# A change to a kernel

A Trainium2 kernel in Tile. Each change is traced through the code before it is run; then its result is given, and at the end why.

## The inputs

From the reference program:

~~~python
D_MODEL = 2048
BATCH = 1
SEQ = 512
DEPTH = 1
D_MIX = D_MODEL
ATT_WIDTH = D_MIX // 2
ATT_HEADS = 16
ATT_HEAD_DIM = ATT_WIDTH // ATT_HEADS
DILATED_PATTERNS = ((128, 1), (512, 4), (2048, 16))
GLA_WIDTH = D_MIX - ATT_WIDTH
GLA_HEADS = 4
GLA_KEY_WIDTH = GLA_WIDTH // 2
GLA_DK = GLA_KEY_WIDTH // GLA_HEADS
GLA_DV = GLA_WIDTH // GLA_HEADS
GLA_GATE_RANK = 16
GLA_GATE_NORM = 16.0
GLA_CHUNK = 64
REL_BUCKETS = 32
REL_MAX_DIST = 1024
EPS = 1e-6
NEG_INF = -1e30
PROJ_SIZES = (ATT_WIDTH, ATT_WIDTH, ATT_WIDTH, ATT_WIDTH,
              GLA_KEY_WIDTH, GLA_KEY_WIDTH, GLA_WIDTH, GLA_WIDTH,
              GLA_GATE_RANK, GLA_GATE_RANK)
PROJ_COLS = int(sum(PROJ_SIZES))
PROJ_SPLITS = [int(s) for s in np.cumsum(PROJ_SIZES)[:-1]]
kernel_name = "hybrid_dilated_attn_gla_block"
_drawn_inputs = setup_inputs
def setup_inputs(seed: int = 0) -> dict:
    key = jax.random.key(seed)
    ks = jax.random.split(key, 14)
    f32 = jnp.float32
    x = jax.random.normal(ks[0], (BATCH, SEQ, D_MODEL), f32)
    c = jax.random.normal(ks[1], (BATCH, D_MODEL), f32)
    w_cond = jax.random.normal(ks[2], (DEPTH, D_MODEL, 3 * D_MODEL), f32) * (0.5 * D_MODEL ** -0.5)
    b_cond = jax.random.normal(ks[3], (DEPTH, 3 * D_MODEL), f32) * 0.02
    w_in = jax.random.normal(ks[4], (DEPTH, D_MODEL, PROJ_COLS), f32) * (D_MODEL ** -0.5)
    gla_gate_up_fwd = jax.random.normal(ks[5], (DEPTH, GLA_GATE_RANK, GLA_KEY_WIDTH), f32) * (GLA_GATE_RANK ** -0.5)
    gla_gate_bias_fwd = jax.random.normal(ks[6], (DEPTH, GLA_KEY_WIDTH), f32) * 0.01
    gla_gate_up_bwd = jax.random.normal(ks[7], (DEPTH, GLA_GATE_RANK, GLA_KEY_WIDTH), f32) * (GLA_GATE_RANK ** -0.5)
    gla_gate_bias_bwd = jax.random.normal(ks[8], (DEPTH, GLA_KEY_WIDTH), f32) * 0.01
    gla_norm_gain = 1.0 + 0.02 * jax.random.normal(ks[9], (DEPTH, GLA_WIDTH), f32)
    rel_bias = jax.random.normal(ks[10], (REL_BUCKETS, ATT_HEADS), f32) * 0.5
    w_out = jax.random.normal(ks[11], (DEPTH, D_MIX, D_MODEL), f32) * (D_MIX ** -0.5)
    final_gain = 1.0 + 0.02 * jax.random.normal(ks[12], (D_MODEL,), f32)
    return {"x": x, "c": c, "w_cond": w_cond, "b_cond": b_cond, "w_in": w_in,
            "gla_gate_up_fwd": gla_gate_up_fwd, "gla_gate_bias_fwd": gla_gate_bias_fwd,
            "gla_gate_up_bwd": gla_gate_up_bwd, "gla_gate_bias_bwd": gla_gate_bias_bwd,
            "gla_norm_gain": gla_norm_gain, "rel_bias": rel_bias, "w_out": w_out,
            "final_gain": final_gain}
def setup_inputs(seed=0):
    import zlib
    import numpy as np
    out = dict(_drawn_inputs(seed))
    spreads = {}
    factors = {'b_cond': 3.817,
     'gla_gate_up_fwd': 3.991,
     'gla_gate_bias_fwd': 49.709,
     'gla_gate_up_bwd': 3.325,
     'gla_gate_bias_bwd': 42.043,
     'gla_norm_gain': 29.018,
     'rel_bias': 5.499,
     'final_gain': 8.358}
    for name, (base, spread) in spreads.items():
        noise = np.random.default_rng([zlib.crc32(name.encode()), seed]).standard_normal(out[name].shape)
        drawn = base * np.exp(spread * noise) if base else spread * noise
        out[name] = __import__('jax').numpy.asarray(drawn.astype(out[name].dtype))
    for name, factor in factors.items():
        out[name] = (out[name] * factor).astype(out[name].dtype)
    return out
~~~

## The kernel

This version passes the check below. Parts that the changes do not touch are left out, as marked.

~~~python
import heapq
from contextlib import ExitStack, nullcontext
import numpy as np
import concourse.bass as bass
import concourse.tile as tile
from concourse import mybir
from concourse._compat import with_exitstack
F32 = mybir.dt.float32
F32R = mybir.dt.float32r
I32 = mybir.dt.int32
AF = mybir.ActivationFunctionType
ALU = mybir.AluOpType
PSUM = bass.MemoryType.PSUM
DRAM = bass.MemoryType.DRAM
P = 128
S = 512
D = 2048
KT = D // P
# ... lines 19 to 23 left out
NREL = 2 * S - 1
# ... lines 25 to 28 left out
def _units():
# ... lines 30 to 36 left out
    return {
        "sa": (r(O_AV, 1024), 1),
        "sb": (r(O_GQ) + qk(0, 1), 1),
        "qk2": (qk(2, 3), 2),
        "qk4": (qk(4, 5), 2),
        "qk6": (qk(6, 7), 2),
        "lr": (r(O_LR, 32), 16),
        "gk": (r(O_GK), 2),
        "gv0": (r(O_GV), 2),
        "gv1": (r(O_GV + 512), 2),
        "ag0": (r(O_AG), 2),
        "ag1": (r(O_AG + 512), 2),
        "gg0": (r(O_GG), 2),
        "gg1": (r(O_GG + 512), 2),
# ... lines 51 to 60 left out
def _runs():
    bucket = _t5_bucket(np.arange(-(S - 1), S))
    seen, at = np.unique(bucket, return_index=True)
    seen = seen[np.argsort(at)]
    runs = []
    for j in range(2):
        cols = np.arange(512 * j, min(512 * j + 512, NREL))
        part = []
        for b, v in enumerate(seen):
            c = cols[bucket[cols] == v] - 512 * j
            if len(c):
                assert len(c) == c[-1] + 1 - c[0]
                if len(c) == 1 and part and part[-1][3]:
                    part[-1][1] = c[0] + 1
                else:
                    part.append([c[0], c[-1] + 1, b, len(c) == 1])
        k = len(part) // 2
        runs.append([[tuple(int(v) for v in r) for r in h] for h in (part[:k], part[k:])])
    return [int(v) for v in seen], runs
BUCKETS, RUNS = _runs()
NREL_B = len(BUCKETS)
E = mybir.EngineType
# ... lines 83 to 96 stand in the diff
    after = {n: [] for n in tasks}
    for n, t in tasks.items():
        for d in t[2]:
            after[d].append(n)
    at = {n: 0.0 for n in tasks}
    events = [(t, i, "", e) for i, (e, t) in enumerate(ready.items())]
    heapq.heapify(events)
    count = len(events)
    busy = dict(ready)
    waiting = {e: [n for n in tasks if tasks[n][0] == e and not left[n]] for e in ready}
    order = []
    while events:
        now, _, kind, x = heapq.heappop(events)
        if kind == "give":
            free[x] += 1
        if kind == "done":
            for n in after[x]:
                left[n] -= 1
                e = tasks[n][0]
                lat = 0.0 if tasks[x][0] == e else 0.9 if tasks[x][0] == "DMA" else 0.2
                at[n] = max(at[n], now + lat)
                if not left[n]:
                    waiting[e].append(n)
                    heapq.heappush(events, (at[n], count, "", e))
                    count += 1
        for e in ready:
            if busy[e] > now + 1e-6:
                continue
            for n in sorted(waiting[e], key=lambda n: -tasks[n][3]):
                _, dur, _, _, _, take, give = tasks[n]
                if at[n] > now + 1e-6 or (take and not free[take]):
# ... lines 128 to 132 left out
                order.append(n)
                new = [(busy[e], "", e), (busy[e], "done", n)]
                if give:
                    new.append((busy[e] + (1.5 if give == "raw" else 0.15), "give", give))
# ... lines 137 to 140 left out
    assert len(order) == len(tasks)
    return order
@with_exitstack
def block_kernel(ctx: ExitStack, tc: tile.TileContext, a: dict):
    nc = tc.nc
    cst = ctx.enter_context(tc.tile_pool(name="cst", bufs=1))
    hp = ctx.enter_context(tc.tile_pool(name="hp", bufs=2))
    wp = ctx.enter_context(tc.tile_pool(name="wp", bufs=3))
    b8 = ctx.enter_context(tc.tile_pool(name="b8", bufs=8))
    mid = ctx.enter_context(ExitStack())
    t2 = mid.enter_context(tc.tile_pool(name="t2", bufs=16))
    gp = mid.enter_context(tc.tile_pool(name="gp", bufs=2))
# ... lines 153 to 156 left out
    dp = ctx.enter_context(tc.tile_pool(name="dp", bufs=1, space=DRAM))
    ctx.enter_context(tc.manual_schedule(engines={E.PE}))
    def T2(name, dt=F32, parts=P):
        return t2.tile([parts, 512], dt, tag="t2", name=name)
    def B8(name, shape, dt=F32):
        return b8.tile([P] + shape, dt, tag="b8", name=name)
    def PJ(name):
        return pp.tile([P, 512], F32, tag="pj", bufs=5, name=name)
    def PA(name):
        return pp.tile([P, 512], F32, tag="pa", bufs=3, name=name)
    mm = nc.tensor.matmul
    tt = nc.vector.tensor_tensor
    stt = nc.vector.scalar_tensor_tensor
# ... lines 170 to 172 left out
    def three(ps, lh, ll, rh, rl, first, last, more=False):
        mm(ps, lh, rh, start=first, stop=False, skip_group_check=more)
        mm(ps, ll, rh, start=False, stop=False, skip_group_check=more)
        mm(ps, lh, rl, start=False, stop=last, skip_group_check=more)
    def const(name, shape, dt=F32):
        t = cst.tile(shape, dt, tag=name, name="c_" + name)
# ... lines 179 to 193 left out
    def RAW(name, shape):
        return wp.tile([P] + shape, F32, tag="raw", bufs=4, name=name)
    start_w = {}
    def start_load(st, k, n=1):
        raw = RAW(f"raw{st}{k}", [1024])
# ... lines 199 to 215 left out
    sel, ch, cl = (T2(n, F32R) for n in ("sel", "c_hi", "c_lo"))
    psw = PA("warm")
    pcs = [PJ(f"pc{j}") for j in range(4)]
    def warm(n):
        for _ in range(n):
            mm(psw, hot[:, :P], hot, start=True, stop=True)
    def spread(j, t, first):
        mm(pcs[j], sel[:, P * j:P * j + P], t, start=first, stop=not first)
    with tc.manual_schedule(engines=PLANNED):
# ... lines 225 to 237 left out
        act(sel[:4], cin[:, 512:], AF.Copy)
        tt(cl[:4], cin[:, :512], ch[:4].bitcast(F32), op=ALU.subtract)
        nc.vector.tensor_scalar(bcond[:, 16:32], bcond[:, 16:32], 1.0, None, op0=ALU.add)
# ... lines 241 to 246 left out
    def cond_sum(dst, w, with_, init):
        nc.vector.tensor_tensor_reduce(out=w, in0=w, in1=with_, op0=ALU.mult, op1=ALU.add,
                                       scale=1.0, scalar=init, accum_out=dst)
    grow = dp.tile([NH, 1024], F32, tag="grow", name="grow")
    rows = []
    def row_load():
        rows.extend(T2(f"bias{j}", parts=NH) for j in range(2))
        rows.append(T2("rel", parts=NH))
        nc.sync.dma_start(rows[2][:, :NREL_B], a["rel"])
        for j in range(2):
            nc.sync.dma_start(rows[j], a["row"][:, 512 * j:512 * j + 512])
    def row_part(j, i):
        t, rel, neg = rows[j], rows[2][:, :NREL_B], rows[2][:, NREL_B:2 * NREL_B]
        if (j, i) == (0, 0):
            act(neg, rel, AF.Copy, scale=-1.0)
        for lo, hi, b, single in RUNS[j][i]:
            if single:
                tt(t[:, lo:hi], t[:, lo:hi], rel[:, b:b + hi - lo], op=ALU.subtract)
            else:
                act(t[:, lo:hi], t[:, lo:hi], AF.Identity, bias=neg[:, b:b + 1])
        if i:
# ... lines 268 to 275 stand in the diff
    def fetch(i):
        if i < len(groups) and i not in raws:
# ... lines 278 to 304 stand in the diff
    def paced(dst, src, **how):
        with tc.issue_after(last["pool"]) if "pool" in last else nullcontext():
            move = nc.gpsimd.dma_start(dst, src, max_dma_last_dim=8192, **how).ins
        tc.add_manual_dep(move, last["hi"].name, mybir.DependencyInfo(
# ... lines 309 to 328 stand in the diff
        return [((q + 0.5) / n, x) for q, x in enumerate(r)]
    def split(i):
        split_hi(i)
        split_lo(i)
    def split_lo(i):
        if i in raws and i not in low:
            u, g = groups[i]
            raw = raws[i].rearrange("p k c -> p (k c)")
            hi, lo = wts[i]
            last["lo"] = tt(lo, raw, hi.bitcast(F32), op=ALU.subtract).ins
            low.add(i)
    def split_hi(i):
        if i < len(groups) and i not in wts:
# ... lines 342 to 347 stand in the diff
                dst = t[:, 0, :], t[:, 1, :]
            wts[i] = dst or (wp.tile([P, 1024], F32R, tag="whi", name=f"{u}{g}h"),
                             wp.tile([P, 1024], F32R, tag="wlo", name=f"{u}{g}l"))
            last["hi"] = act(wts[i][0], raw, AF.Copy).ins
    tasks = {}
    def task(name, eng, dur, deps, prio, fn, take=None, give=None):
        tasks[name] = (eng, dur, deps, prio, fn, take, give)
    x_of = lambda k: xt[k // 4][:, k % 4, :]
    spl, psb, vraw, vv, sqs = {}, {}, {}, {}, {}
    scale = cst.tile([P, KT], F32, tag="scale", name="scale")
    shift = cst.tile([P, KT], F32, tag="shift", name="shift")
    part = cst.tile([P, 3], F32, tag="part", name="part")
    ssum = T2("ssum")
    rstd = gp.tile([P, 512], F32, tag="g", name="rstd")
    rcol = cst.tile([P, 4], F32, tag="rcol", name="rcol")
    def sums(k, e):
        cb = cond_tiles[k, e]
        init = bcond[:, 16 + k:17 + k] if e == 0 else bcond[:, k:k + 1]
        dst = (shift if e else scale)[:, k:k + 1]
        if k == e == 0:
            to = [part[:, z:z + 1] for z in range(3)] + [dst]
            for z in range(4):
                c = slice(512 * z, 512 * z + 512)
# ... lines 371 to 373 left out
    def u_high(k):
        act(h_hi[:, k, :], x_of(k), AF.Copy, scale=scale[:, k:k + 1])
    def u_low(k):
        stt(h_lo[:, k, :], x_of(k), scale[:, k:k + 1], h_hi[:, k, :].bitcast(F32),
            op0=ALU.mult, op1=ALU.subtract)
    def square(k):
        sqs[k] = T2(f"sq{k}") if k else ssum
        act(sqs[k], x_of(k), AF.Square)
    def add_square(k):
        tt(ssum, ssum, sqs.pop(k), op=ALU.add)
    def sum_row():
        psb["row"] = PJ("pss")
        mm(psb["row"], ones, ssum, start=True, stop=True)
    def sum_col():
        psb["col"] = PJ("psc")
        for i in range(4):
            mm(psb["col"][:, i:i + 1], ssum[:, i * P:i * P + P], ones[:, 0:1], start=True, stop=True)
    def inv_rms(dst, src):
        act(dst, src, AF.Ln, bias=epst, scale=1.0 / D)
        act(dst, dst, AF.Exp, scale=-0.5)
    def scaled(k):
        stt(x_of(k), x_of(k), scale[:, k:k + 1], rstd, op0=ALU.mult, op1=ALU.mult)
    def h_high(k):
        act(h_hi[:, k, :], x_of(k), AF.Identity, bias=shift[:, k:k + 1])
    def h_low(k):
        stt(h_lo[:, k, :], x_of(k), shift[:, k:k + 1], h_hi[:, k, :].bitcast(F32),
            op0=ALU.add, op1=ALU.subtract)
    def w_high(st, k, c=slice(0, 1024)):
# ... lines 402 to 404 left out
    def w_low(st, k, c=slice(0, 1024)):
        hi, lo = spl[st, k]
        tt(lo[:, c], start_w[st, k][:, c], hi[:, c].bitcast(F32), op=ALU.subtract)
    def first_products(z, e):
        (wh, wl), hh, hl = spl["a", 0], h_hi[:, 0, :], h_lo[:, 0, :]
# ... lines 410 to 418 left out
        ps, (wh, wl), hh, hl = psb[st, j], spl[st, k], h_hi[:, k, :], h_lo[:, k, :]
# ... lines 420 to 428 left out
    def v_parts(j, g):
        src = vraw[j][:, 256 * g:256 * g + 256].rearrange("p (h e) -> p h e", h=4)
# ... lines 431 to 439 left out
        act(hi, src, AF.Copy, scale=r)
    def v_low(j, g):
        hi, lo, src, r = vps.pop((j, g))
        stt(lo, src, r, hi.bitcast(F32), op0=ALU.mult, op1=ALU.subtract)
    gla = {}
# ... lines 445 to 570 left out
    def attention(pairs):
# ... lines 572 to 578 left out
        def score(h, i):
            def go():
                if h % 8 == 0 and i == 0:
                    cat[h // 8] = B8(f"cat{h // 8}", [4, 512])
                if i == 1 and h != heads[-1]:
                    g_load(h + 1)
                qs, ks, kl, _ = stacks[h]
                q = slice(P * i, P * i + P)
                ps = PA(f"s{h}{i}")
                mm(ps, qs[:, q], ks, start=True, stop=False)
                mm(ps, qs[:, q], kl, start=False, stop=True)
                t = T2(f"p{h}{i}")
                st = sm.tile([P, 3], F32, tag="st", name=f"st{h}{i}", bufs=6)
                nc.vector.tensor_tensor_reduce(
                    out=t, in0=ps, in1=gt[h][:, P * i:P * i + 512], op0=ALU.add, op1=ALU.min,
                    scale=1.0, scalar=3e38, accum_out=st[:, 0:1])
                act(t, t, AF.Exp, bias=st[:, 0:1], scale=-1.0, accum_out=st[:, 1:2])
                nc.vector.reciprocal(st[:, 2:3], st[:, 1:2])
                if (h, i) in ((15, 2), (15, 3)):
                    act(t, t, AF.Copy, scale=st[:, 2:3])
                else:
                    last["pool"] = nc.gpsimd.tensor_scalar(t, t, st[:, 2:3], 1.0, op0=ALU.mult, op1=ALU.mult).ins
                pr_[h, i] = t
            return go
        def turn(h, i):
            def go():
                half, ii = divmod(i, 2)
                if ii == 0:
                    pt[h, half] = B8(f"pt{h}{half}", [2, 4, 256], F32R)
                t = pr_.pop((h, i))
                pk = PA(f"t{h}{i}")
                for kt in range(4):
                    nc.tensor.transpose(pk[:, kt * P:kt * P + P], t[:, kt * P:kt * P + P], ident)
                hi = pt[h, half][:, 0, :, P * ii:P * ii + P]
                lo = pt[h, half][:, 1, :, P * ii:P * ii + P]
                src = pk.rearrange("p (k q) -> p k q", k=4)
                act(hi, src, AF.Copy)
                tt(lo, src, hi.bitcast(F32), op=ALU.subtract)
            return go
        def values(h, half):
            def go():
                t = pt.pop((h, half))
                po = PA(f"o{h}{half}")
                for kt in range(4):
                    for w in range(2):
                        mm(po[:, :256], vv[h // 4][:, kt, h % 4, :], t[:, w, kt, :],
                           start=kt == 0 and w == 0, stop=kt == 3 and w == 1)
                oh = sm.tile([64, 256], F32, tag="oh", name=f"oh{h}{half}", bufs=1)
                act(oh, po[64:128, :256], AF.Copy)
                own = stacks[h][3]
                p = h // 2
                dst = cat[p // 4][own, p % 4, 256 - 256 * half:512 - 256 * half]
                tt(dst[:, ::-1], po[0:64, :256], oh, op=ALU.add)
# ... lines 632 to 646 left out
        at = [start + (q + 0.5) / len(items) * span for q in range(len(items))]
# ... lines 648 to 651 left out
    def gate_half(m, z):
        t = []
        def load():
            if m % 2 and (z or m < 12):
                t.append(two.tile([P, 1024], F32, tag="lh"[1 - z], name=f"rawg{m}{z}"))
# ... lines 657 to 661 left out
        def go():
            raw = t[0]
            with tc.issue_after(last["lo"]), tc.issue_after(masked[-1]) if masked else nullcontext():
                if z == 0:
                    cond_sum(gate0[:, m:m + 1], raw, crow[0], bcond[:, 32 + m:33 + m])
                else:
                    cond_sum(gate[:, m:m + 1], raw, crow[1], gate0[:, m:m + 1])
# ... lines 669 to 673 left out
    def shift_row():
# ... lines 675 to 682 left out
    def bias_half(m, z):
        t = []
        def load():
            t.append(two.tile([P, 1024], F32, tag="h", name=f"rawv{m}{z}") if z else RAW(f"rawv{m}{z}", [1024]))
            nc.sync.dma_start(t[0], a["wv"][m, z])
        def go():
            raw = t[0]
            with tc.issue_after(last["lo"]):
                if z == 0:
                    nc.vector.tensor_tensor_reduce(out=raw, in0=raw, in1=shb[0][:, :1024], op0=ALU.mult, op1=ALU.add,
                                                   scale=1.0, scalar=0.0, accum_out=vbias0[:, m:m + 1])
                else:
                    cond_sum(vbias[:, m:m + 1], raw, shb[0][:, 1024:], vbias0[:, m:m + 1])
# ... lines 696 to 698 left out
    def some_sums(name):
        r = [sum_work.pop(0) for _ in range(SUMS_IN.get(name, len(sum_work)))]
        n = len(r)
        loads = [(max(q - 0.8, 0.05) / n, x[0]) for q, x in enumerate(r)]
        return sorted(loads + [((q + 0.7) / n, x[1]) for q, x in enumerate(r)], key=lambda x: x[0])
    def gla_head(h):
        gq, gk = gla["q"][:, h, :], gla["k"][:, h, :]
        gv = gla[f"v{h // 2}"][:, :, 256 * (h % 2):256 * (h % 2) + 256]
        dirs = [dict(), dict()]
        pos = []
        def gates(d):
            def go():
# ... lines 711 to 722 left out
                rst = gla["rst"]
# ... lines 724 to 746 left out
        def turn(d):
            def go():
                n, x = f"{h}{d}", dirs[d]
                pk = PA("kt" + n)
                for j, c in enumerate(x["order"]):
                    nc.tensor.transpose(pk[:, j * P:j * P + P], x["ki"][:, c * P:c * P + P], ident)
                x["kit"] = T2("kit" + n)
                act(x["kit"][:, :384], pk[:, :384], AF.Copy)
            return go
        def states(d):
            def go():
                n, x = f"{h}{d}", dirs[d]
                sc, prev, x["stq"] = x["sc"], None, []
                pkv = [PA(f"kv{n}{j}") for j in range(2)]
                for j, c in enumerate(x["order"]):
                    o = 256 * (j % 2)
                    mm(pkv[j // 2][:, o:o + 256], x["kit"][:, j * P:j * P + P], gv[:, c, :],
                       start=True, stop=True)
                for j, c in enumerate(x["order"]):
                    o = 256 * (j % 2)
                    kv = pkv[j // 2][:, o:o + 256]
                    st = sm.tile([P, 256], F32, tag="stt", name=f"st{n}{j}", bufs=2)
                    if prev is None:
                        nc.vector.tensor_scalar(st, kv, sc[:, 2, c:c + 1], None, op0=ALU.mult)
                    else:
                        dc = sm.tile([P, 256], F32, tag="stt", name=f"dc{n}{j}", bufs=2)
                        nc.gpsimd.tensor_scalar(dc, prev, sc[:, 1, c:c + 1], 1.0,
                                                op0=ALU.mult, op1=ALU.mult)
                        stt(st, kv, sc[:, 2, c:c + 1], dc, op0=ALU.mult, op1=ALU.add)
                    prev = st
                    nx = c + 1 if d == 0 else c - 1
                    if j % 2 == 0:
                        sq2 = T2(f"sq{n}{j}")
                    act(sq2[:, o:o + 256], st, AF.Copy, scale=sc[:, 0, nx:nx + 1])
                    x["stq"].append((nx, sq2, o))
            return go
        def att():
            patt = []
            for d in range(2):
                pa = PA(f"att{h}{d}")
                for c in range(4):
                    cs = slice(c * P, c * P + P)
                    mm(pa[:, cs], dirs[d]["ki"][:, cs], dirs[d]["qi"][:, cs], start=True, stop=True)
                patt.append(pa)
            at = T2(f"at{h}")
            at3 = at.rearrange("p (n t) -> p n t", n=4)
            act(at, patt[1], AF.Copy)
            nc.vector.copy_predicated(at3, maskf.unsqueeze(1).to_broadcast([P, 4, P]),
                                      patt[0].rearrange("p (n t) -> p n t", n=4))
            masked.append(stt(at3, ident.unsqueeze(1).to_broadcast([P, 4, P]), 1.0, at3,
                              op0=ALU.add, op1=ALU.mult).ins)
            dirs[0]["at"] = at
        def outs(v):
            def go():
                po = PA(f"go{h}{v}")
                for c in range(4):
                    cs = slice(c * P, c * P + P)
                    terms = [(gv[:, c, v * P:v * P + P], dirs[0]["at"][:, cs])]
                    for d in range(2):
                        for nx, sq2, o in dirs[d]["stq"]:
                            if nx == c:
                                terms.append((sq2[:, o + v * P:o + v * P + P], dirs[d]["qi"][:, cs]))
                    for i, (l, r) in enumerate(terms):
                        mm(po[:, cs], l, r, start=i == 0, stop=i == len(terms) - 1)
                sq = T2(f"gsq{h}{v}")
                act(sq, po, AF.Square)
                pos.append((po, sq))
                if v == 1:
                    tt(sq, sq, pos[0][1], op=ALU.add)
            return go
        def norm():
            pn = PA(f"gn{h}")
            sq = pos[1][1]
            hi, lo = T2(f"gsh{h}", F32R), T2(f"gsl{h}", F32R)
            act(hi, sq, AF.Copy)
            tt(lo, sq, hi.bitcast(F32), op=ALU.subtract)
            mm(pn, onesr, hi, start=True, stop=False)
            mm(pn, onesr, lo, start=False, stop=True)
            r = T2(f"gr{h}")
            act(r, pn, AF.Ln, bias=epst, scale=1.0 / 256)
            act(r, r, AF.Exp, scale=-0.5)
            for v in range(2):
                m = 2 * h + v
                if m % 4 == 0:
# ... lines 831 to 839 stand in the diff
        with tc.high_priority(offset=20):
            go()
    spill = []
    def unit(name, natural, side=(), lr=None):
        side = sorted(spill + list(side) + block_sums(name), key=lambda x: x[0])
        spill[:] = [(at - 1, go) for at, go in side if at >= 1]
        side = [x for x in side if x[0] < 1]
        ps = [PJ(f"ps_{name}_{i}") for i in range(4)]
        pos, tick, ticks = 0, 0, 64
        for g in range(KT // 2):
            i0 = gi[name, g]
            split_hi(i0)
            split_hi(i0 + 1)
            for ahead in (2,) if name in SUMS_IN or name == "gg1" else (2, 3):
                fetch(i0 + ahead)
            split_lo(i0)
            hi, lo = wts[i0]
            for i in range(4):
                for kk in range(2):
                    k = 2 * g + kk
                    rh, rl = h_hi[:, k, :], h_lo[:, k, :]
                    if natural:
                        t = slice(i * P, i * P + P)
                        cw = slice(kk * 512, kk * 512 + 512)
                        three(ps[i], rh[:, t], rl[:, t], hi[:, cw], lo[:, cw], k == 0, k == KT - 1)
                    else:
                        c = slice(kk * 512 + i * P, kk * 512 + i * P + P)
                        three(ps[i], hi[:, c], lo[:, c], rh, rl, k == 0, k == KT - 1)
                    tick += 1
                    if tick % 8 == 2:
                        split_lo(i0 + 1)
                    while pos < len(side) and side[pos][0] * ticks <= tick:
                        urgent(side[pos][1])
                        pos += 1
                if lr is not None:
                    lr(4 * g + i)
        while pos < len(side):
            urgent(side[pos][1])
            pos += 1
        return ps
    def gate_evict(ps, catt, name, bias=None):
        for i in range(4):
            sg = T2(f"sg{name}{i}")
            act(sg, ps[i], AF.Silu)
            if bias is None:
                tt(catt[:, i, :], catt[:, i, :], sg, op=ALU.mult)
# ... lines 886 to 891 stand in the diff
    two = mid.enter_context(tc.tile_pool(name="two", bufs=1, reuse_waits="tile"))
    crow = {}
    def cond_half(z):
        crow[z] = two.tile([P, 1024], F32, tag="lh"[z], name=f"crow{z}")
        nc.sync.dma_start(crow[z], bass.AP(cond_row.tensor, cond_row.offset + 1024 * z, [[0, P], [1, 1024]]))
# ... lines 897 to 945 stand in the diff
    ps = unit("gg0", False, gla_head(3) + some_sums("gg0"))
    gate_evict(ps, cat[2], "g0")
    half = [slice(0, 256), slice(256, 512)]
    def part(z, c):
        return cat[z][:, :, half[c]]
    ops = {}
    def operand(name, tiles):
        ops[name] = [t.rearrange("p k (two c) -> p (k two) c", two=2) for t in tiles]
    def halves(name, z, src):
        hi, lo = (t[:, 4 * z:4 * z + 4, :] for t in ops[name])
        def go():
            act(hi, src, AF.Copy)
            tt(lo, src, hi.bitcast(F32), op=ALU.subtract)
        return go
    for n in ("A11", "S3"):
        operand(n, [B8(f"{n}{e}", [4, 512], F32R) for e in "hl"])
    def diff(z):
        d = gp.tile([P, 4, 256], F32, tag="g", name=f"diff{z}")
        tt(d, part(z, 0), part(z, 1), op=ALU.subtract)
        halves("S3", z, d)()
    def to_s1(z):
        tt(part(z, 1), part(2 + z, 1), part(z, 1), op=ALU.subtract)
    def to_s2(z):
        stt(part(z, 0), part(z, 1), -1.0, part(z, 0), op0=ALU.mult, op1=ALU.subtract)
    def to_s4(z):
        tt(part(z, 0), part(2 + z, 0), part(z, 0), op=ALU.add)
    side = [(0.05, halves("A11", 0, part(0, 0))), (0.2, halves("A11", 1, part(1, 0))),
            (0.35, lambda: diff(0)), (0.5, lambda: diff(1)),
            (0.65, lambda: to_s1(0)), (0.8, lambda: to_s2(0))]
    ps = unit("gg1", False, side + some_sums("gg1"))
    gate_evict(ps, cat[3], "g1")
# ... lines 977 to 979 left out
    op = ctx.enter_context(tc.tile_pool(name="op", bufs=1, reuse_waits="tile"))
    for e in "hl":
        t = hp.tile([P, KT, 512], F32R, tag="h", name="c_" + e)
        for z, n in enumerate(("S2", "A22", "S1", "S4")):
            ops.setdefault(n, []).append(
                t[:, 4 * z:4 * z + 4, :].rearrange("p k (two c) -> p (k two) c", two=2))
    gate_b = op.tile([P, 2048], F32, tag="gate", name="gate_b")
    def gate_row():
# ... lines 988 to 990 left out
        act(gt_[:KT, :P], pg[:KT, :P], AF.Copy)
        garow = dp.tile([KT, P], F32, tag="garow", name="garow")
        nc.sync.dma_start(garow, gt_[:KT, :P])
        nc.sync.dma_start(gate_b, bass.AP(garow.tensor, garow.offset, [[0, P], [1, D]]))
    def E_(name):
        return op.tile([P, 512], F32, tag="e", bufs=3, name=name)
# ... lines 997 to 999 left out
    def x_again(pair):
        def go():
            for y in range(2):
                t = B8(f"x{pair}{y}", [4, 512])
                for n in range(2):
                    i = 2 * y + n
                    nc.sync.dma_start(t[:, 2 * n:2 * n + 2, :].rearrange("p k c -> p (k c)"),
                                      a["x"][i * P:i * P + P, 1024 * pair:1024 * pair + 1024])
                    for z in range(2):
                        xo[i, 2 * pair + z] = t[:, 2 * n + z, :]
        return go
    def gain_rows(pair):
        def go():
            for j in (2 * pair, 2 * pair + 1):
                fgain[j] = op.tile([P, 512], F32, tag="fg", bufs=2, name=f"fgain{j}")
                nc.sync.dma_start(fgain[j], bass.AP(a["fgain"].tensor, a["fgain"].offset + 512 * j,
                                                    [[0, P], [1, 512]]))
# ... lines 1017 to 1029 left out
        tt(x_, t, x_, op=ALU.add)
# ... lines 1031 to 1050 left out
    def finish(i, j, s):
        r = inverse(i, j, s)
        rest = [z for z in range(4) if z != j]
        stt(xo[i, j], xo[i, j], r, fgain[j], op0=ALU.mult, op1=ALU.mult)
# ... lines 1055 to 1065 left out
        stt(xo[i, j], xo[i, j], r, fgain[j], op0=ALU.mult, op1=ALU.mult)
# ... lines 1067 to 1074 left out
    def product(pair, prod, ps, first, last, rows=(0, 1)):
        ah, al = ops[with_[prod]]
        for g in range(4):
            s = (pair * len(OUT_ORDER) + OUT_ORDER.index(prod)) * 4 + g
            i0 = gi["O", s]
            ahead = 0 in rows
# ... lines 1081 to 1088 left out
            wh, wl = wts[i0]
# ... lines 1090 to 1113 left out
    for pair, (l, r) in enumerate(OUT_PAIRS):
        end = pair == 1
        g1 = [PA(f"g1{pair}{n}") for n in range(2)]
        product(pair, "P1", g1, True, True)
        p1 = keep(f"p1{pair}", g1)
        gx = [PJ(f"gx{pair}{n}") for n in range(2)]
        product(pair, "P7", gx, True, True)
        p7 = keep(f"p7{pair}", gx)
# ... lines 1122 to 1132 left out
        g2 = [PJ(f"g2{pair}{n}") for n in range(2)]
# ... lines 1134 to 1136 left out
        g3 = [PJ(f"g3{pair}0"), PA(f"g3{pair}1")]
# ... lines 1138 to 1150 left out
def _constants():
    f = np.float32
    rel = np.arange(-(S - 1), S)
    mult = np.zeros(NREL)
# ... lines 1155 to 1159 left out
    rst = np.ones((P, 512), f)
# ... lines 1161 to 1165 left out
def _layout(x, c, w_cond, b_cond, w_in, gla_gate_up_fwd, gla_gate_bias_fwd, gla_gate_up_bwd,
# ... lines 1167 to 1184 left out
    up = np.zeros((4, 2, 16, 2, 512), np.float32)
# ... lines 1186 to 1212 left out
~~~

## The check

Each version is built for the chip and then run in the instruction-level simulator with its race detector on. The run must end, and the outputs must be finite and agree with the reference within bounds. A version can fail by a data race, a semaphore race, a deadlock, NaN or inf, wrong values, a read of memory that it has not written, or a refusal by the build. The simulator fills memory that was never written with NaN and refuses most reads of bytes that still belong to an earlier tile. Tile gives a tile its slot at its first write; tiles of one tag take their slots in the order in which the code first writes them, while other ready work may be reordered; a deadlock over slots is found when the kernel is built.

## Change 1, to the kernel above

~~~diff
--- before.py
+++ after.py
@@ -83,14 +83,15 @@
 PLANNED = {E.Pool, E.DVE, E.Activation, E.SP}
 ATT_AT = (0.17, 0.8, 0.04, 0.05, 0.05)
 GLA_AT = (0.01, 0.02, 0.33, 0.46, 0.46, 0.56, 0.64, 0.76, 0.76, 0.88)
-GLA_FIRST = 0.2
-SUMS_IN = {"qk6": 4, "gk": 4, "gv0": 9, "gv1": 3, "ag0": 7, "ag1": 8, "gg0": 9}
+GLA_FIRST = (0.42, 0.45, 0.6, 0.66, 0.75, 0.79, 0.84, 0.9, 0.92, 0.97)
+SUMS_IN = {"qk4": 5, "qk6": 5, "gk": 6, "ag0": 8, "ag1": 8, "gg0": 9}
 OUT_ORDER = ("P1", "P7", "P6", "P4", "P5", "P3", "P2")
 OUT_PAIRS = ((0, 1), (3, 2))
-OUT_WEIGHTS = {"P1": "11", "P7": "T3", "P6": "T2", "P4": "T4", "P5": "T1", "P3": "22", "P2": "21"}
-OUT_SUMS = {"T1": ("11", "12"), "T3": ("12", "22"), "T2": ("T1", "22"), "T4": ("T2", "21")}
+VAL_ORDER = ("P1", "P7", "P6", "P4", "P2", "P5", "P3")
+WEIGHTS = {"P1": "11", "P7": "T3", "P6": "T2", "P4": "T4", "P5": "T1", "P3": "22", "P2": "21"}
+BLOCK_SUMS = {"T3": ("12", "22"), "T2": ("T3", "11"), "T4": ("T2", "21"), "T1": ("11", "12")}
 OUT_DEEP = 6
-SUM_OPS_IN = {"qk2": 9, "qk4": 9, "qk6": 6, "gk": 6, "gv0": 4, "gv1": 5, "ag0": 7, "ag1": 7, "gg0": 6, "gg1": 5}
+SUM_OPS_IN = {"qk2": 11, "qk4": 11, "qk6": 10, "gk": 9, "V": 6, "ag0": 9, "ag1": 8, "gg0": 8, "gg1": 8}
 def _plan(tasks, free, ready):
     free = dict(free)
     left = {n: len(t[2]) for n, t in tasks.items()}
@@ -268,8 +269,9 @@
             nc.gpsimd.dma_start(grow[:, 512 * j:512 * j + 512], t)
     h_hi = hp.tile([P, KT, 512], F32R, tag="h", name="h_hi")
     h_lo = hp.tile([P, KT, 512], F32R, tag="h", name="h_lo")
-    order = ["qk2", "qk4", "qk6", "gk", "gv0", "gv1", "ag0", "ag1", "gg0", "gg1"]
-    groups = [(u, g) for u in order for g in range(KT // 2)]
+    groups = [(u, g) for u in ("qk2", "qk4", "qk6", "gk") for g in range(KT // 2)]
+    groups += [("V", s) for s in range(4 * len(VAL_ORDER))]
+    groups += [(u, g) for u in ("ag0", "ag1", "gg0", "gg1") for g in range(KT // 2)]
     groups += [("O", s) for s in range(2 * 4 * len(OUT_ORDER))]
     gi = {ug: i for i, ug in enumerate(groups)}
     raws, wts, low, last = {}, {}, set(), {}
@@ -278,27 +280,45 @@
             u, g = groups[i]
             if u == "O":
                 raws[i] = out_fetch(g)
+            elif u == "V":
+                raws[i] = val_fetch(g)
             else:
                 raws[i] = RAW(f"raw_{u}{g}", [2, 512])
                 nc.sync.dma_start(raws[i], a["w_" + u][g])
-    def out_block(pair, which, g):
-        l, r = OUT_PAIRS[pair]
-        j, z = {"11": (l, g), "21": (l, 4 + g), "12": (r, g), "22": (r, 4 + g)}[which]
-        return a[f"w_o{j}"][z]
-    def out_fetch(s):
-        pair, q = divmod(s, 4 * len(OUT_ORDER))
-        what, g = OUT_WEIGHTS[OUT_ORDER[q // 4]], q % 4
-        if s % 2 and s >= OUT_DEEP:
-            t = op.tile([P, 2, 512], F32, tag="raw", bufs=3, name=f"raw_O{s}")
-        else:
-            t = RAW(f"raw_O{s}", [2, 512])
-        if what in OUT_SUMS:
+    def block(pair, which, g):
+        z = 4 * (which[0] == "2") + g
+        if pair == "V":
+            return a["w_gv0" if which[1] == "1" else "w_gv1"][z]
+        return a[f"w_o{OUT_PAIRS[pair][which[1] == '2']}"][z]
+    def block_load(t, pair, what, g):
+        if what in BLOCK_SUMS:
             d = dsum[pair, what, g]
             nc.sync.dma_start(t.rearrange("p k c -> p (k c)"),
                               bass.AP(d.tensor, d.offset, [[1024, P], [1, 1024]]))
         else:
-            nc.sync.dma_start(t, out_block(pair, what, g))
+            nc.sync.dma_start(t, block(pair, what, g))
         return t
+    def out_tile(s, name):
+        if s % 2 and s >= OUT_DEEP:
+            return op.tile([P, 2, 512], F32, tag="raw", bufs=3, name=name)
+        return RAW(name, [2, 512])
+    second = {}
+    def out_fetch(s):
+        pair, q = divmod(s, 4 * len(OUT_ORDER))
+        what, g = WEIGHTS[OUT_ORDER[q // 4]], q % 4
+        t = out_tile(s, f"raw_O{s}")
+        if what == "T1":
+            block_load(t, pair, "11", g)
+            second[gi["O", s]] = block_load(out_tile(s + 1, f"raw_P{s}"), pair, "12", g)
+            return t
+        return block_load(t, pair, what, g)
+    def val_fetch(s):
+        what, g = WEIGHTS[VAL_ORDER[s // 4]], s % 4
+        if s % 3 and (s % 3 == 1 or s < 22):
+            t = two.tile([P, 2, 512], F32, tag=" hl"[s % 3], name=f"raw_V{s}")
+        else:
+            t = RAW(f"raw_V{s}", [2, 512])
+        return block_load(t, "V", what, g)
     dsum = {}
     def flat(t):
         return bass.AP(t.tensor, t.offset, [[2048, 64], [1, 2048]])
@@ -309,20 +329,26 @@
             mybir.DependencyClass.Sync, mybir.DependencyReason.DATA), reason="paced")
     def sum_start(pair, name, g):
         def go():
-            src = OUT_SUMS[name][0]
+            src = BLOCK_SUMS[name][0]
             dsum[pair, name, g] = t = dp.tile([64, 2048], F32, tag=f"{name}{pair}{g}", name=f"{name}{pair}{g}")
-            paced(t, flat(dsum[pair, src, g] if src in OUT_SUMS else out_block(pair, src, g)))
+            paced(t, flat(dsum[pair, src, g] if src in BLOCK_SUMS else block(pair, src, g)))
         return go
     def sum_add(pair, name, g):
         def go():
-            paced(dsum[pair, name, g], flat(out_block(pair, OUT_SUMS[name][1], g)), accum_op=ALU.add)
+            paced(dsum[pair, name, g], flat(block(pair, BLOCK_SUMS[name][1], g)), accum_op=ALU.add)
         return go
-    sum_ops = []
-    for s in range(13):
-        for lag, fn, name in ((0, sum_start, "T1"), (0, sum_start, "T3"), (1, sum_add, "T1"), (1, sum_add, "T3"),
-                              (2, sum_start, "T2"), (3, sum_add, "T2"), (4, sum_start, "T4"), (5, sum_add, "T4")):
-            if 0 <= s - lag < 8:
-                sum_ops.append(fn(*[((s - lag) // 4), name, (s - lag) % 4]))
+    def steps(keys, names):
+        r = []
+        for s in range(len(keys) + 5):
+            for lag, name in enumerate(names):
+                for fn, q in ((sum_start, s - 2 * lag), (sum_add, s - 2 * lag - 1)):
+                    if 0 <= q < len(keys):
+                        r.append(fn(keys[q][0], name, keys[q][1]))
+        return r
+    sum_ops = steps([("V", g) for g in range(4)], ("T3", "T2", "T4"))
+    for q, (fn, g) in enumerate((fn, g) for fn in (sum_start, sum_add) for g in range(4)):
+        sum_ops.insert(3 * q + 1, fn("V", "T1", g))
+    sum_ops += steps([(pair, g) for pair in range(2) for g in range(4)], ("T3", "T2", "T4"))
     def block_sums(name):
         n = SUM_OPS_IN[name]
         r = [sum_ops.pop(0) for _ in range(n)]
@@ -342,6 +368,8 @@
             fetch(i)
             u, g = groups[i]
             raw = raws[i].rearrange("p k c -> p (k c)")
+            if i in second:
+                tt(raw, raw, second[i].rearrange("p k c -> p (k c)"), op=ALU.add)
             dst = None
             if (u, g) == ("O", len(groups) - gi["O", 0] - 4):
                 t = b8.tile([P, 2, 1024], F32R, tag="b8", name="wlast")
@@ -831,9 +859,7 @@
                     cat[2 + m // 4] = B8(f"cat{2 + m // 4}", [4, 512])
                 stt(cat[2 + m // 4][:, m % 4, :], pos[v][0], ggain[:, m:m + 1], r,
                     op0=ALU.mult, op1=ALU.mult)
-        at = GLA_AT
-        if h == 0:
-            at = [GLA_FIRST + (1 - GLA_FIRST) * x for x in at]
+        at = GLA_AT if h else GLA_FIRST
         return list(zip(at, [gates(0), gates(1), turn(0), turn(1), states(0), states(1), att,
                              outs(0), outs(1), norm]))
     def urgent(go):
@@ -886,6 +912,40 @@
             else:
                 stt(catt[:, i, :], catt[:, i, :], bias[:, i:i + 1], sg, op0=ALU.add, op1=ALU.mult)
         lnexp()
+    s_rows = {(n, z): dp.tile([P, 1024], F32, tag=f"{n}{z}", name=f"{n}{z}")
+              for n in ("S3", "S1", "S2", "S4") for z in range(2)}
+    def h_part(h, th, kh, kp):
+        k = 8 * kh + 2 * kp
+        return h[:, k:k + 2, 256 * th:256 * th + 256].bitcast(F32)
+    def pair_tile(name):
+        t = T2(name)
+        return t, t.rearrange("p (k c) -> p k c", k=2)
+    def s_store(n, kp, t):
+        nc.sync.dma_start(s_rows[n, kp // 2][:, 512 * (kp % 2):512 * (kp % 2) + 512], t)
+    def minus_a21(n, th, kh, kp):
+        t, t3 = pair_tile(f"{n}{kp}")
+        e, e3 = pair_tile(f"{n}e{kp}")
+        tt(t3, h_part(h_hi, th, kh, kp), h_part(h_hi, 1, 0, kp), op=ALU.subtract)
+        tt(e3, h_part(h_lo, th, kh, kp), h_part(h_lo, 1, 0, kp), op=ALU.subtract)
+        tt(t, t, e, op=ALU.add)
+        s_store(n, kp, t)
+        return t3
+    def token_sums(kp):
+        def s3():
+            with tc.issue_after(last["lo"]):
+                minus_a21("S3", 0, 0, kp)
+        def rest():
+            with tc.issue_after(last["lo"]):
+                s1 = minus_a21("S1", 1, 1, kp)
+                t2, t23 = pair_tile(f"S2{kp}")
+                stt(t23, s1, -1.0, h_part(h_hi, 0, 0, kp), op0=ALU.mult, op1=ALU.subtract)
+                tt(t23, t23, h_part(h_lo, 0, 0, kp), op=ALU.subtract)
+                s_store("S2", kp, t2)
+                t4, t43 = pair_tile(f"S4{kp}")
+                tt(t43, t23, h_part(h_hi, 0, 1, kp), op=ALU.add)
+                tt(t43, t43, h_part(h_lo, 0, 1, kp), op=ALU.add)
+                s_store("S4", kp, t4)
+        return [(0.3, s3), (0.75, rest)]
     cond_row = dp.tile([1, 2048], F32, tag="cond_row", name="cond_row")
     nc.sync.dma_start(cond_row, sb[0:1, :])
     first.close()
@@ -897,49 +957,133 @@
     for p in range(2):
         qk_evict(p, psb["b", 4 + 2 * p], psb["b", 5 + 2 * p])
     for n, p in (("qk2", 0), ("qk4", 2), ("qk6", 4)):
-        ps = unit(n, False, attention((p, p + 1)) + ([(0.05, shift_row)] + some_sums(n) if p == 4 else []))
+        ps = unit(n, False, attention((p, p + 1)) + token_sums(p // 2)
+                  + ([(0.05, shift_row)] if p == 2 else []) + (some_sums(n) if p else []))
         for q in range(2):
             qk_evict(p + 2 + q, ps[2 * q], ps[2 * q + 1])
-    ps = unit("gk", False, attention((6, 7)) + [(0.5, lambda: cond_half(0))] + some_sums("gk"))
+    ps = unit("gk", False, attention((6, 7)) + token_sums(3) + some_sums("gk"))
     gla["k"] = B8("gkt", [4, 512])
     for i in range(4):
         act(gla["k"][:, i, :], ps[i], AF.Copy)
-    lrb = B8("lrb", [KT, 32])
-    nc.sync.dma_start(lrb, a["w_lr"][0])
-    lrs = B8("lrs", [KT, 2, 32], F32R)
-    act(lrs[:, :, 0, :], lrb, AF.Copy)
-    tt(lrs[:, :, 1, :], lrb, lrs[:, :, 0, :].bitcast(F32), op=ALU.subtract)
+    lrb = T2("lrb")
+    nc.sync.dma_start(lrb.rearrange("p (k c) -> p k c", k=KT), a["w_lr"][0])
+    lrs = gp.tile([P, KT, 2, 32], F32R, tag="g", name="lrs")
+    lrb3 = lrb.rearrange("p (k c) -> p k c", k=KT)
+    act(lrs[:, :, 0, :], lrb3, AF.Copy)
+    tt(lrs[:, :, 1, :], lrb3, lrs[:, :, 0, :].bitcast(F32), op=ALU.subtract)
     plr = PA("plr")
-    at_tick = {8 + 3 * k // 2: k for k in range(KT)}
-    def lr_tick(n):
-        if n in at_tick:
-            k = at_tick[n]
-            w = lrs[:, k, :, :].rearrange("p a b -> p (a b)")
-            mm(plr[:64], w, h_hi[:, k, :], start=k == 0, stop=False)
-            mm(plr[:64], w, h_lo[:, k, :], start=False, stop=k == KT - 1)
-    ps = unit("gv0", True, some_sums("gv0"), lr=lr_tick)
+    def low_rank(k):
+        w = lrs[:, k, :, :].rearrange("p a b -> p (a b)")
+        mm(plr[:64], w, h_hi[:, k, :], start=k == 0, stop=False)
+        mm(plr[:64], w, h_lo[:, k, :], start=False, stop=k == KT - 1)
+    lrt = T2("lrt", parts=32)
+    upr = []
+    def up_load():
+        upr.append(RAW("upr", [2, 512]))
+        nc.sync.dma_start(upr[0], a["up"])
+        gla["rst"] = T2("rst")
+        nc.scalar.dma_start(gla["rst"], a["rst"])
+    def up_split():
+        gla["up"] = gp.tile([P, 2, 512], F32R, tag="g", name="ups")
+        act(gla["up"], upr[0], AF.Copy)
+        tt(gla["up"][64:128], upr[0][64:128], gla["up"][64:128].bitcast(F32), op=ALU.subtract)
+    def lr_stack():
+        lrr = gp.tile([P, 512], F32R, tag="g", name="lrst")
+        act(lrt, plr[32:64], AF.Copy)
+        tt(lrt, plr[0:32], lrt, op=ALU.add)
+        for g in range(2):
+            act(lrr[64 * g:64 * g + 32], lrt, AF.Copy)
+            tt(lrr[64 * g + 32:64 * g + 64], lrt, lrr[0:32].bitcast(F32), op=ALU.subtract)
+        gla["lr"] = lrr
     gla["v0"] = B8("gv0", [4, 512])
-    for i in range(4):
-        act(gla["v0"][:, i, :], ps[i], AF.Copy)
-    lrt = T2("lrt", parts=32)
-    lrr = gp.tile([P, 512], F32R, tag="g", name="lrst")
-    act(lrt, plr[32:64], AF.Copy)
-    tt(lrt, plr[0:32], lrt, op=ALU.add)
-    for g in range(2):
-        act(lrr[64 * g:64 * g + 32], lrt, AF.Copy)
-        tt(lrr[64 * g + 32:64 * g + 64], lrt, lrr[0:32].bitcast(F32), op=ALU.subtract)
-    gla["lr"] = lrr
-    upr = RAW("upr", [2, 512])
-    nc.sync.dma_start(upr, a["up"])
-    gla["up"] = gp.tile([P, 2, 512], F32R, tag="g", name="ups")
-    act(gla["up"], upr, AF.Copy)
-    tt(gla["up"][64:128], upr[64:128], gla["up"][64:128].bitcast(F32), op=ALU.subtract)
-    gla["rst"] = T2("rst")
-    nc.scalar.dma_start(gla["rst"], a["rst"])
-    ps = unit("gv1", True, gla_head(0) + some_sums("gv1"))
-    gla["v1"] = B8("gv1", [4, 512])
-    for i in range(4):
-        act(gla["v1"][:, i, :], ps[i], AF.Copy)
+    def h_view(th, kh):
+        return lambda k, t: [h[:, 8 * kh + k, 256 * th + t.start:256 * th + t.stop] for h in (h_hi, h_lo)]
+    s_raw, s_split = {}, {}
+    def s_load(n, z):
+        def go():
+            s_raw[n, z] = RAW(f"raw{n}{z}", [1024])
+            nc.sync.dma_start(s_raw[n, z], s_rows[n, z])
+        return go
+    def s_parts(n, z):
+        def go():
+            t = s_split[n, z] = B8(f"v{n}{z}", [2, 1024], F32R)
+            act(t[:, 0, :], s_raw[n, z], AF.Copy)
+            tt(t[:, 1, :], s_raw[n, z], t[:, 0, :].bitcast(F32), op=ALU.subtract)
+        return go
+    def s_view(n):
+        def at(k, t):
+            c = slice(256 * (k % 4) + t.start, 256 * (k % 4) + t.stop)
+            return [s_split[n, k // 4][:, e, c] for e in range(2)]
+        return at
+    tokens = {"P1": h_view(0, 0), "P4": h_view(1, 1), "P2": h_view(0, 1),
+              "P7": s_view("S3"), "P6": s_view("S2"), "P5": s_view("S1"), "P3": s_view("S4")}
+    def values_unit(side):
+        n_groups = 4 * len(VAL_ORDER)
+        for p, n in enumerate(VAL_ORDER):
+            if n in ("P7", "P6", "P5", "P3"):
+                name = {"P7": "S3", "P6": "S2", "P5": "S1", "P3": "S4"}[n]
+                for z in range(2):
+                    q = 4 * p + 2 * z
+                    side.append((max(q - 5, 0.1) / n_groups, s_load(name, z)))
+                    side.append(((q - 1.9) / n_groups, s_parts(name, z)))
+        side = sorted([(x * 4 / 7, go) for x, go in spill] + side + block_sums("V"), key=lambda x: x[0])
+        spill[:] = [(at - 1, go) for at, go in side if at >= 1]
+        side = [x for x in side if x[0] < 1]
+        pos, tick, ticks = 0, 0, 4 * n_groups
+        v0, chains, p7 = gla["v0"], {}, []
+        first_of = {"P1": "g1", "P7": "gx", "P2": "g2", "P3": "g3"}
+        chain_of = {"P1": "g1", "P6": "g1", "P5": "g1", "P7": "gx", "P4": "gx", "P2": "g2", "P3": "g3"}
+        for p, n in enumerate(VAL_ORDER):
+            c_ = chain_of[n]
+            if n in first_of:
+                chains[c_] = [PJ(f"ps_gv_{n}{r}") for r in range(2)]
+            ps = chains[c_]
+            for g in range(4):
+                i0 = gi["V", 4 * p + g]
+                split_hi(i0)
+                split_hi(i0 + 1)
+                for ahead in (2, 3, 4, 5):
+                    fetch(i0 + ahead)
+                split_lo(i0)
+                wh, wl = wts[i0]
+                for r in range(2):
+                    for kk in range(2):
+                        k = 2 * g + kk
+                        ah, al = tokens[n](k, slice(P * r, P * r + P))
+                        cw = slice(512 * kk, 512 * kk + 512)
+                        three(ps[r], ah, al, wh[:, cw], wl[:, cw], n in first_of and k == 0, k == 7,
+                              n not in first_of)
+                        tick += 1
+                        if tick >= 10 and tick % 2 == 0 and tick < 42:
+                            low_rank((tick - 10) // 2)
+                        while pos < len(side) and side[pos][0] * ticks <= tick:
+                            urgent(side[pos][1])
+                            pos += 1
+                    if r == 0:
+                        split_lo(i0 + 1)
+            for r in range(2):
+                if n == "P1":
+                    act(v0[:, r, :], ps[r], AF.Copy)
+                elif n == "P7":
+                    p7.append(T2(f"p7{r}"))
+                    act(p7[r], ps[r], AF.Copy)
+                elif n == "P6":
+                    act(v0[:, 2 + r, :], ps[r], AF.Copy)
+                elif n == "P4":
+                    tt(v0[:, 2 + r, :], ps[r], v0[:, 2 + r, :], op=ALU.add)
+                elif n == "P2":
+                    tt(v0[:, r, :], ps[r], v0[:, r, :], op=ALU.add)
+                elif n == "P5":
+                    if r == 0:
+                        gla["v1"] = B8("gv1", [4, 512])
+                    act(gla["v1"][:, r, :], ps[r], AF.Copy)
+                    stt(gla["v1"][:, 2 + r, :], ps[r], -1.0, p7[r], op0=ALU.mult, op1=ALU.subtract)
+                else:
+                    tt(gla["v1"][:, r, :], ps[r], gla["v1"][:, r, :], op=ALU.subtract)
+        while pos < len(side):
+            urgent(side[pos][1])
+            pos += 1
+    values_unit([(0.1, up_load), (0.3, up_split), (0.385, lr_stack), (0.93, lambda: cond_half(0))] + gla_head(0))
     for j in range(2):
         ps = unit(f"ag{j}", False, gla_head(1 + j) + some_sums(f"ag{j}"))
         gate_evict(ps, cat[j], f"a{j}", vbias[:, 4 * j:4 * j + 4])
~~~

### Trace

1. Inventory in diff order.
 - Constants: `GLA_FIRST` becomes ten positions; `SUMS_IN`, `SUM_OPS_IN`, `VAL_ORDER`, `BLOCK_SUMS` change.
 - Groups: gv0 and gv1 (16 groups) become 28 "V" groups.
 - Fetches: `val_fetch` uses tags "raw", "h", "l"; output product P5 loads two blocks, and `split_hi` adds them.
 - DRAM sums: a new schedule, with T2 built from T3.
 - `gla_head`: positions only.
 - Token sums: T2 tiles, DRAM rows S1 to S4.
 - Units: `shift_row` and the sums start in qk4. `lrb` moves to T2, `lrs` to gp. `values_unit` uses PJ chains, B8 tiles `v{n}{z}`, and tiles `p7`.

2. Is every DRAM sum popped exactly once? V: `steps` over 4 keys gives 4*6=24, plus 8 T1 entries =32. Output: 8*6=48. Total 80; `SUM_OPS_IN` is 11+11+10+9+6+9+8+8+8=80. V's 32 end exactly with qk6 (11+11+10), before the first V fetch in gk. The output sums are all popped by gg1, whose furthest fetch is O1, a plain "11" block.

3. Are sources present in `steps`? At trip s, T3 starts key s and adds key s-1; T2 starts s-2, adds s-3; T4 starts s-4, adds s-5. T2 of key 0 starts at s=2 after T3's add at s=1. Last trip s=len+4 adds T4 of key len-1. The T1 inserts fall at 1,4,...,22, four starts then four adds. DRAM tiles carry dependencies, so the full completion is awaited, as the Trainium skill's DMA page asks of a copy that reads, or an accumulate that follows, another DMA's write.

4. Blocks. `block("V",...)`: "11" is w_gv0[g], "12" w_gv1[g], "21" w_gv0[4+g], "22" w_gv1[4+g]. Each group holds k=2z,2z+1, so `h_view`'s 8*kh+k with k=2g+kk matches. Output blocks equal the old table.

5. Is the algebra right? `minus_a21("S3",0,0)` = A11-A21. S1=A22-A21. S2=-S1-A11=A21-A22-A11. S4=S2+A12. Weights: T3=B12+B22, T2=T3+B11, T4=T2+B21, T1=B11+B12.
 - Token half 1, gv0: P1+P6+P7+P4. The B11 terms: A11+S2+A22=A21. B21: A22. B12: S2+S3+A22=0. B22: the same 0. Correct.
 - gv1 lower is -(P1+P6+P5)-P7. B12: -(S2+S1+S3)=A21, as S2+S1=-A11; B22: -(S2+S3)=A22; B11: -(A11+S2+S1)=0. Correct.
 - gv1 upper is P3-(P1+P6+P5). B12: A11; B22: S4-S2=A12; B11 cancels. Correct.
 - gv0 upper is P1+P2. Correct.
 The evictions follow this: g1 carries P1, then P6, then P5; gx carries P7 then P4, with `p7` copied before P4 adds to it.

6. PSUM chains. `three(..., n in first_of and k == 0, k == 7, n not in first_of)` starts each bank once; P6, P5 and P4 continue without a start. The skill's PSUM page says bits stay set after the last flag, and a synchronised read in the middle is allowed. Tile orders each evict against the next write of its tile. PJ has 5 slots: g1 2, gx 2, g2 takes the fifth and then a gx slot freed by P4's evict. Chain g3 follows P5's evict. No bank is shared. Each DVE evict reads one PSUM operand.

7. Stored S rows. `token_sums` gets kp 0,1,2 from p//2 and 3 in gk. Pair kp writes columns 512*(kp%2) of row kp//2, k-major with 256 tokens; `s_view` reads 256*(k%4) of tile k//4. All eight rows are full before `s_load` at 0.1/28, since `rest` sits at 0.75 of gk. Some names repeat ("S30" in dp and T2); the printed names `st{h}{i}` and `st{n}{j}` already both give "st110", so a repeated name is accepted.

8. Low rank and gate order in V, 112 ticks. `low_rank` runs at even ticks 10..40, k=0..15. `lr_stack` is at 43.1, `gates(0)` at 47, `up_split` at 33.6. `states(0)` is at 84, and v0's last write follows P2, tick 80. `gla["v0"]` exists before `gla_head(0)` is called. gp has 2 slots: lrs, ups, then lrst takes lrs's slot after tick 40. ups is not waiting on anything later.

9. B8 (8 slots). In V q, k, cat0, cat1, v0 hold five. vS30 at group 2.1, vS31 4.1, vS20 6.1, vS21 8.1: each half dies after two groups, so two or three live. At 24.1: five, v1, vS40, vS41 = 8. cat2 comes at 27.2, after vS40's last read in group 25: again 8. v1's write follows P5, when vS11 is dead. Early spill from gk may hold vv3 and a pt tile, but the old code there wanted two slots (lrb, lrs) by tick 8, and now vS30 is wanted at tick 16.

10. Tag "raw" (4 slots): can it close a cycle? Order is V0, V3, rawS30, rawS31, V6, upr, rawS20, V9, rawS21... upr lives from 2.8 to 8.4, so five can be wanted near group 5. The fifth waits only on a split of an older tile: V6 needs whi slots freed by earlier groups, S tiles need B8 as in step 9, upr needs gp. None reads a later raw tile. At the end: V23, S40, V24, S41, V26, V27, A0; S40 splits at 22.1 and S41 at 24.1. A4 waits for A0, and the first gate load waits for A1's low split at tick 2 of ag0, before its sum at 5.6.

11. Tags "h" and "l" (1 slot). V1, V4..V25 in "h"; V2..V20 in "l"; V23 and V26 fall to RAW. V1 is fetched at g=7 of gk after the last bias load (5.6); it waits for that sum, and V1 is needed only in V. `cond_half(0)` at 26.0 takes "l" after V20. Gate raws take "h" after V25. No holder waits on its successor.

12. Sums: 5+5+6=16 before V, which equals eight m by two bias halves; the construction of `sum_work` and `shift_row` is left out, so the split between bias and gate cannot be confirmed. `shift_row` at 0.05 precedes the first bias sum at 0.14.

13. T2 (16 slots): p7 adds two from group 8 to 24, beside rst, qi, ki, kit, sq tiles, about 13 at `states(1)`. The temporaries in `gates` are left out. `rest` needs at most three or four short-lived tiles, which wait on no PE work of their own.

14. Output P5: `second` loads "12" into `out_tile(s + 1)`, the other tag; `split_hi` adds once, before the Copy and before `split_lo` reads raw. Both are released in fetch order. The special index 52 is unchanged.

15. Weighing: nothing printed fails. The riskiest access is the reading of the S rows and the slot chain at group 24.1 in B8, closed by vS11's last read in P5 before v1's first write. What remains is the unseen T2 and `shift_row` demand, a possible deadlock. The forecast is a pass.

Verdict before the run: it passes the check (chance of passing: 75 in 100).

### Result

The version passed the check. It also gave the right result on a Trainium2 chip.

## Why change 1 passed

A near version read memory that it had not written, or went out of bounds:

~~~text
RuntimeError: Attempt to read data for sbuf tensor cat1_2987 (id: 415) accessed memory that's potentially conflicting with
  - vv1_1097 (line 163, id: 154)
~~~

From that version to this one:

~~~diff
--- before.py
+++ after.py
@@ -1027,5 +1027,5 @@
                     side.append((max(q - 5, 0.1) / n_groups, s_load(name, z)))
                     side.append(((q - 1.9) / n_groups, s_parts(name, z)))
-        side = sorted(side + block_sums("V"), key=lambda x: x[0])
+        side = sorted([(x * 4 / 7, go) for x, go in spill] + side + block_sums("V"), key=lambda x: x[0])
         spill[:] = [(at - 1, go) for at, go in side if at >= 1]
         side = [x for x in side if x[0] < 1]
~~~

The easiest place to break is the hand-over between units. `unit("gk", ...)` keeps side work whose position is 1 or more in `spill`. The old consumer was `unit`, which merges `spill` before overwriting it; `values_unit` is a new consumer with its own list.

The line that keeps it right is `side = sorted([(x * 4 / 7, go) for x, go in spill] + side + block_sums("V"), ...)`. The factor is exact: `unit` has 64 ticks and this one 4 * 28 = 112, and 64/112 = 4/7, so the late work keeps its pace in ticks.

The near version sorts only `side + block_sums("V")`, and the next line, `spill[:] = ...`, then discards what gk left. Its message names a read of `cat1` in memory that belonged to `vv1`. `cat[1]` is written by the `values` step of attention heads 8 to 15. Likely the lost closures include the last such writes, and the reader is the gating in `gate_evict(ps, cat[j], ...)` for j = 1; the message gives neither, and the position list of `attention` is left out.

The deciding rule comes from the message and the stated check: bytes of a slot that the new tile never wrote still belong to the earlier tile. The code shows the merge that gets them written.

The trace in hindsight. The forecast was right, but no step decided this place. Step 9 mentions "Early spill from gk" only for slot space and never asks whether `values_unit` takes the spill over; step 15 names the S rows and B8 as riskiest instead.

Step 9 is false in "now vS30 is wanted at tick 16": its position is (4 - 1.9)/28, times 112 = 8.4, so tick 9. Tick 16.4 is vS31's. Step 11 is incomplete in "Gate raws take "h" after V25": `tag="lh"[1 - z]` puts only the z = 0 halves in "h", and the z = 1 halves go to "l", which `crow0` takes before them.

Steps 12 and 13 rested on left-out lines (`sum_work`, `shift_row`, the temporaries in `gates`), and step 10's end on a brief guess at the gate loads. The pass settles the build's slot doubts for "raw", T2 and B8. The algebra, the counts of 80 and 32 sums, and the PSUM chains recount correctly.

To carry over. When a new loop replaces one that also consumed a carry-over list, check that it merges the list before overwriting it, and that positions are rescaled to its tick count; dropped closures may be the only writers of part of a tile.
